# A change to a kernel

A Trainium2 kernel in Tile for eight cores. Each change is traced through the code before it is run; then its result is given, and at the end why.

## The inputs

From the reference program:

~~~python
D_MODEL = 1024
BATCH = 1
SEQ = 2048
DEPTH = 1
PLE_DIM = 256
D_RG = D_MODEL // 2
RG_BLOCKS = 8
RG_BLOCK = D_RG // RG_BLOCKS
CONV_WIDTH = 4
RG_C = 8.0
D_HG = D_MODEL // 2
HG_HEAD_DIM = 128
HG_HEADS = D_HG // HG_HEAD_DIM
HG_CHUNK = 64
D_MIX = D_RG + D_HG
D_IN = 2 * D_RG + 4 * D_HG
EPS = 1e-6
kernel_name = "hymba_style_rglru_hgrn2_block"
_drawn_inputs = setup_float32
def setup_float32(seed: int = 0) -> dict:
    key = jax.random.key(0)
    ks = jax.random.split(key, 20)
    f32 = jnp.float32
    nrm = lambda k, shape, scale: scale * jax.random.normal(k, shape, f32)
    u = jax.random.uniform(ks[10], (DEPTH, D_RG), f32, minval=0.9, maxval=0.999)
    s = u ** (1.0 / RG_C)
    rg_lambda = jnp.log(s) - jnp.log1p(-s)
    return {
        "x": jax.random.normal(ks[0], (BATCH, SEQ, D_MODEL), f32),
        "p": jax.random.normal(ks[1], (DEPTH, BATCH, SEQ, PLE_DIM), f32),
        "norm_mix_w": 1.0 + nrm(ks[2], (DEPTH, D_MODEL), 0.1),
        "w_in": nrm(ks[3], (DEPTH, D_MODEL, D_IN), D_MODEL ** -0.5),
        "conv_w": nrm(ks[4], (DEPTH, CONV_WIDTH, D_RG), CONV_WIDTH ** -0.5),
        "conv_b": nrm(ks[5], (DEPTH, D_RG), 0.01),
        "rg_wa": nrm(ks[6], (DEPTH, RG_BLOCKS, RG_BLOCK, RG_BLOCK), RG_BLOCK ** -0.5),
        "rg_ba": nrm(ks[7], (DEPTH, D_RG), 0.1),
        "rg_wx": nrm(ks[8], (DEPTH, RG_BLOCKS, RG_BLOCK, RG_BLOCK), RG_BLOCK ** -0.5),
        "rg_bx": nrm(ks[9], (DEPTH, D_RG), 0.1),
        "rg_lambda": rg_lambda,
        "hg_lb": nrm(ks[11], (DEPTH + 1, D_HG), 0.1),
        "hg_norm_w": 1.0 + nrm(ks[12], (DEPTH, HG_HEAD_DIM), 0.1),
        "w_out": nrm(ks[13], (DEPTH, D_MIX, D_MODEL), D_MIX ** -0.5),
        "ple_norm_w": 1.0 + nrm(ks[14], (DEPTH, D_MODEL), 0.1),
        "w_ple_gate": nrm(ks[15], (DEPTH, D_MODEL, D_MODEL), D_MODEL ** -0.5),
        "b_ple_gate": nrm(ks[16], (DEPTH, D_MODEL), 0.1),
        "w_ple_proj": nrm(ks[17], (DEPTH, PLE_DIM, D_MODEL), PLE_DIM ** -0.5),
        "final_norm_w": 1.0 + nrm(ks[18], (D_MODEL,), 0.1),
    }
def setup_float32(seed=0):
    import zlib
    import numpy as np
    out = dict(_drawn_inputs(seed))
    spreads = {}
    factors = {'conv_b': 2.691,
     'rg_ba': 8.0,
     'rg_bx': 7.498,
     'hg_lb': 8.0,
     'ple_norm_w': 3.428,
     'b_ple_gate': 3.397}
    for name, (base, spread) in spreads.items():
        noise = np.random.default_rng([zlib.crc32(name.encode()), seed]).standard_normal(out[name].shape)
        drawn = base * np.exp(spread * noise) if base else spread * noise
        out[name] = __import__('jax').numpy.asarray(drawn.astype(out[name].dtype))
    for name, factor in factors.items():
        out[name] = (out[name] * factor).astype(out[name].dtype)
    return out
def setup_inputs():
    return {k: jnp.asarray(v).astype(jnp.bfloat16) for k, v in setup_float32(0).items()}
~~~

## The kernel

This version passes the check below. Parts that the changes do not touch are left out, as marked.

~~~python
import math
import numpy as np
from concourse import bass, mybir
from concourse.libnrt import PhysicalAddress, get_fabric, logical_to_physical_core_id
AF = mybir.ActivationFunctionType
ALU = mybir.AluOpType
AX = mybir.AxisListType
BF = mybir.dt.bfloat16
F32 = mybir.dt.float32
def input_shard_spec():
    return {"p": (None, None, ("core_a", "core_b", "hbm"), None)}
NCOL = 80
# ... lines 13 to 22 left out
def kernel(tc, ins, outs):
    nc = tc.nc
    out = outs[0]
    with tc.sbuf_pool(name="sb", bufs=1) as sb, tc.sbuf_pool(name="wp", bufs=6) as wp, tc.psum_pool(
        name="ps", bufs=1
    ) as ps, tc.manual_schedule(
        engines={mybir.EngineType.PE, mybir.EngineType.Activation, mybir.EngineType.DVE, mybir.EngineType.Pool}
    ):
        _body(tc, nc, ins, out, sb, wp, ps)
def _body(tc, nc, ins, out, sb, wp, ps):
    V, S, G, T = nc.vector, nc.scalar, nc.gpsimd, nc.tensor
    ET = mybir.EngineType
    SHARE = {"tf": "A", "aa": "A", "h2_0": "A", "logf": "B", "uu": "B", "h2_1": "B", "bcs": "C", "y2": "C", "h1_0": "C", "dd": "D", "h1_1": "D", "tr": "xn", "h2w0": "xn", "dg": "F", "h2w1": "F", "m0": "kk", "hn0": "xc", "hn1": "ti", "hT0": "kmT", "hT1": "mlt", "ot0": "q", "hs": "xab", "hl": "D0"}
    def st(shape, dt, name):
        return sb.tile(shape, dt, name=name, tag=SHARE.get(name, name))
    def pj():
        return ps.tile([128, 512], F32, name="pj", tag="pj", bufs=4)
    def sm():
        return ps.tile([128, 512], F32, name="sm", tag="sm", bufs=2)
    def tp():
        return ps.tile([128, 1024], BF, name="tp", tag="tp", bufs=2)
    xs = st([128, 2, 1024], BF, "xs")
    xh = st([3, 1024], BF, "xh")
    psb = st([128, 2, 256], BF, "psb")
    wpj = st([128, 2, 1024], BF, "wpj")
    prow = st([57, 128], BF, "prow")
    tab = st([128, NCOL], F32, "tab")
    fwb = st([128, 1024], BF, "fwb")
    brow = st([1, 1024], BF, "brow")
    ctab = nc.inline_tensor(_core_table(), name="core_table")
    x = ins["x"][0]
    warm = st([128, 1], F32, "warm")
    V.memset(warm[:], 0.0)
    S.activation(out=warm[:], in_=warm[:], func=AF.Exp)
    pid = nc.sync.partition_id()
    for n in range(2):
        nc.sync.dma_start(out=xs[:, n, :], in_=x[bass.ds(pid * 256 + n * 128, 128), :])
    nc.sync.dma_start(out=xh[:], in_=x[bass.ds((pid * 256 + 2045) % 2048, 3), :])
    def rows(eng, lo, n, src):
        eng.dma_start(out=prow[lo : lo + n, :], in_=src)
    ident = st([128, 128], BF, "ident")
    mhalf = st([128, 4], F32, "mhalf")
    wbd = [st([128, 4, 128], BF, nm + "_bd") for nm in ("rg_wa", "rg_wx")]
    rows(S, 0, 8, ins["norm_mix_w"][0].rearrange("(k p) -> k p", p=128))
    rows(S, 8, 16, ins["conv_w"][0].rearrange("j (k p) -> (j k) p", p=128))
    rows(S, 24, 4, ins["conv_b"][0].rearrange("(k p) -> k p", p=128))
    rows(S, 36, 4, ins["rg_lambda"][0].rearrange("(k p) -> k p", p=128))
    rows(G, 40, 8, ins["hg_lb"][:, :].rearrange("a (k p) -> (a k) p", p=128))
    rows(G, 28, 4, ins["rg_ba"][0].rearrange("(k p) -> k p", p=128))
    rows(G, 32, 4, ins["rg_bx"][0].rearrange("(k p) -> k p", p=128))
    rows(G, 48, 1, ins["hg_norm_w"][:, :])
    rows(G, 49, 8, ins["ple_norm_w"][0].rearrange("(k p) -> k p", p=128))
    G.memset(ident[:], 1.0)
    G.affine_select(out=ident[:], in_=ident[:], compare_op=ALU.is_equal, fill=0.0, base=0, pattern=[[-1, 128]], channel_multiplier=1)
    dmy = st([128, 512], BF, "dmy")
    V.memset(dmy[:], 0.0)
    def keep_warm(cnt):
        for _ in range(cnt):
            a = pj()
            T.matmul(a[:], lhsT=dmy[:, 0:128], rhs=dmy[:], start=True, stop=True)
    V.memset(mhalf[:], -0.5)
    V.memset(wbd[0][:], 0.0)
    V.memset(wbd[1][:], 0.0)
    def wchunk(src, eng, gate=False):
        t = wp.tile([128, 8, 512], BF, name="wc", tag="wc")
        if gate:
            V.memset(t[:, 0, 0:1], 0.0)
        eng.dma_start(out=t[:], in_=src.rearrange("(k p) c -> p k c", p=128))
        return t
    w_in = ins["w_in"][0]
    W = {}
    def wload(key, idx):
        W[key] = wchunk(w_in[:, idx * 512 : (idx + 1) * 512], nc.sync)
    wload("f", 3)
    nc.sync.dma_start(out=psb[:], in_=ins["p"][0, 0].rearrange("(b p) d -> p b d", p=128))
    nc.sync.dma_start(out=tab[:], in_=ctab[bass.ds(pid, 1), :].to_broadcast([128, NCOL]))
    wload("xa", 0)
    for nm, t in zip(("rg_wa", "rg_wx"), wbd):
        src = ins[nm][0].rearrange("(b two) i j -> two i b j", two=2)
        for h in range(2):
            nc.sync.dma_start(out=t[h * 64 : h * 64 + 64, :, h * 64 : h * 64 + 64], in_=src[h])
    wload("v", 4)
    wload("q", 2)
    wload("g", 5)
    wload("ga", 1)
    nc.sync.dma_start(out=brow[:], in_=ins["b_ple_gate"][:, :])
    nc.sync.dma_start(out=wpj[:], in_=ins["w_ple_proj"][0].rearrange("(k p) c -> p k c", p=128))
    wo = [wchunk(ins["w_out"][0][:, 0:512], nc.sync)]
    ones_bf = st([128, 128], BF, "ones_bf")
    V.memset(ones_bf[:], 1.0)
    ones_f = st([128, 256], F32, "ones_f")
    V.memset(ones_f[:], 1.0)
    eps_t = st([128, 1], F32, "eps_t")
    V.memset(eps_t[:], 1e-6)
    lnsc = st([128, 1], F32, "lnsc")
    V.memset(lnsc[:], math.log(128.0**-0.5))
    lnhalf = st([128, 1], F32, "lnhalf")
    V.memset(lnhalf[:], math.log(0.5))
    tiny = st([128, 1], F32, "tiny")
    V.memset(tiny[:], 1e-36)
    cmask = st([128, 128], BF, "cmask")
    xT = st([128, 8, 260], BF, "xT")
    xn = st([128, 2, 1024], BF, "xn")
    xhn = st([3, 1024], BF, "xhn")
    junk = st([128, 1024], BF, "junk")
    junk2 = st([128, 1024], BF, "junk2")
    ss = st([128, 4], F32, "ss")
    rs = st([128, 4], F32, "rs")
# ... lines 131 to 140 stand in the diff
    G.affine_select(out=cmask[:], in_=cmask[:], compare_op=ALU.is_ge, fill=0.0, base=0, pattern=[[1, 128]], channel_multiplier=-1)
    PT = st([128, 2, 512], BF, "PT")
    G.memset(PT[:], 0.0)
    pc = st([128, 57], F32, "pc")
    nwb = st([128, 16], BF, "nwb")
    keep_warm(12)
    for n in range(2):
        V.tensor_scalar(xn[:, n, :], xs[:, n, :], rs[:, n : n + 1], None, ALU.mult)
        if n == 0:
            pcp = tp()
            T.transpose(pcp[:, 0:57], prow[:], ident[:57, :57])
            V.tensor_copy(pc[:], pcp[:, 0:57])
            V.tensor_copy(nwb[:, 0:8], pcp[:, 0:8])
# ... lines 154 to 160 stand in the diff
            T.transpose(d[:, kk_ * 128 : kk_ * 128 + 128], src[:, k * 128 : k * 128 + 128], ident[:])
        V.tensor_tensor(dst[:, 0:NV, :], ta[:, 0 : NV * 128].rearrange("p (k t) -> p k t", k=NV), nwb[:, wcol : wcol + NV].unsqueeze(2).to_broadcast([128, NV, 128]), ALU.mult)
        for k in range(NV, 8):
            S.activation(out=dst[:, k, :], in_=tb[:, (k - NV) * 128 : (k - NV) * 128 + 128], func=AF.Copy, scale=pc[:, pcb + k : pcb + k + 1])
    for n in range(2):
        trans_T(xT[:, :, 4 + n * 128 : 132 + n * 128], xn[:, n, :], 0)
        keep_warm(2)
# ... lines 168 to 178 stand in the diff
            for k in range(2):
                T.matmul(a[:], lhsT=pT[:, k, n * 128 : n * 128 + 128], rhs=wpj[:, k, hf * 512 : hf * 512 + 512], start=k == 0, stop=k == 1)
            S.activation(out=pp[:, n, hf * 512 : hf * 512 + 512], in_=a[:], func=AF.Copy, scale=0.5)
    lam = pc[:, 36:40]
    sp1 = st([128, 4], F32, "sp1")
    sp2 = st([128, 4], F32, "sp2")
    sp8n = st([128, 4], F32, "sp8n")
    sp1b = st([128, 4], F32, "sp1b")
    lbm = st([128, 4], F32, "lbm")
    lbe = st([128, 8], F32, "lbe")
    lA = st([128, 4], F32, "lA")
    lAn = st([128, 4], F32, "lAn")
    lB = st([128, 4], F32, "lB")
    hba = st([128, 8], F32, "hba")
    V.tensor_scalar(sp1[:], lam, -1.0, None, ALU.mult)
    V.tensor_tensor(sp2[:], sp1[:], lam, ALU.min)
    V.tensor_scalar(sp1[:], sp1[:], 0.0, None, ALU.max)
    V.tensor_tensor(lbm[:], pc[:, 40:44], pc[:, 44:48], ALU.max)
    V.tensor_tensor(lbe[:, 0:4], pc[:, 40:44], lbm[:], ALU.subtract)
    V.tensor_tensor(lbe[:, 4:8], pc[:, 44:48], lbm[:], ALU.subtract)
    V.tensor_scalar(hba[:], pc[:, 28:36], 0.5, None, ALU.mult)
    S.activation(out=lbe[:], in_=lbe[:], func=AF.Exp)
    S.activation(out=sp2[:], in_=sp2[:], func=AF.Exp)
    def params():
        V.tensor_tensor(lbm[:], lbe[:, 0:4], lbe[:, 4:8], ALU.add)
        V.reciprocal(lbm[:], lbm[:])
        V.tensor_tensor(lB[:], lbe[:, 4:8], lbm[:], ALU.mult)
        V.tensor_scalar(lA[:], lB[:], 0.5, None, ALU.mult)
        V.tensor_scalar(lAn[:], lB[:], -0.5, None, ALU.mult)
        V.tensor_tensor(lB[:], lbe[:, 0:4], lbm[:], ALU.mult)
        V.tensor_tensor(lB[:], lB[:], lA[:], ALU.add)
        V.tensor_copy(nwb[:, 8:16], pc[:, 49:57])
    def proj(key, pair):
        a = pj()
        for i in range(2):
            cb = pair * 2 + i
            for k in range(8):
                T.matmul(a[:, i * 256 : i * 256 + 256], lhsT=W[key][:, k, cb * 128 : cb * 128 + 128], rhs=xT[:, k, 4:260], start=k == 0, stop=k == 7)
# ... lines 217 to 232 stand in the diff
    ti = st([128, 4, 256], BF, "ti")
    trs = st([128, 4], F32, "trs")
    tf = st([128, 4, 256], F32, "tf")
# ... lines 236 to 264 stand in the diff
            cb = 2 * pr + i
            T.matmul(a[:, i * 256 : i * 256 + 256], lhsT=wbd[gi][:, cb, :], rhs=xc[:, cb, :], start=True, stop=True)
        for i in range(2):
            cb = 2 * pr + i
            if gi == 0:
# ... lines 270 to 327 stand in the diff
    ya = st([128, 4, 256], BF, "ya")
    m0 = st([128, 4, 128], F32, "m0")
    m01 = st([128, 4, 128], BF, "m01")
    m01a = st([128, 4, 128], F32, "m01a")
    ex1 = st([128, 8, 33], F32, "ex1")
    rx1 = st([128, 8, 33], F32, "rx1")
    ex1b = ex1[:].bitcast(BF)
    rx1b = rx1[:].bitcast(BF)
    ex2 = st([128, 8, 64], BF, "ex2")
    rx2 = st([128, 8, 64], BF, "rx2")
    exL = st([128, 4], F32, "exL")
    rxL = st([128, 8, 4], F32, "rxL")
    exH = st([128, 4], F32, "exH")
# ... lines 341 to 370 stand in the diff
        V.tensor_tensor(tmp[:], rxL[:].rearrange("p i b -> p b i").unsqueeze(2).to_broadcast([128, 4, 8, 8]), mm.unsqueeze(1).to_broadcast([128, 4, 8, 8]), ALU.mult)
        V.tensor_reduce(wr[:], tmp[:], AX.X, ALU.add)
# ... lines 373 to 390 stand in the diff
        gs = st([128, 4, 256], BF, "gs")
# ... lines 392 to 416 stand in the diff
                T.matmul(a[:, h * 128 + 64 : h * 128 + 128], lhsT=km[:, 2 * h + n, :], rhs=qm[:, 2 * h + n, 64:128], start=True, stop=True)
                T.matmul(a[0:64, h * 128 : h * 128 + 64], lhsT=km[:, 2 * h + n, 0:64], rhs=qm[:, 2 * h + n, 0:64], start=True, stop=True)
            av = a[:].rearrange("p (h c) -> p h c", h=4)
# ... lines 420 to 435 stand in the diff
                S.activation(out=junk[:, 0:128], in_=o[:, h * 128 : h * 128 + 128], func=AF.Square, scale=128.0**-0.5, accum_out=v[:, h : h + 1])
# ... lines 437 to 450 stand in the diff
            ons.append(on)
        def yb_block(n):
            t0 = tp()
            for h in range(4):
                T.transpose(t0[:, h * 128 : h * 128 + 128], ons[n][:, h * 128 : h * 128 + 128], ident[:])
            V.scalar_tensor_tensor(yb[:, n], t0[:, 0:512].rearrange("p (h c) -> p h c", h=4), pc[:, 48:49], gs[:, :, n * 128 : n * 128 + 128], ALU.mult, ALU.mult)
        acc = {}
        def wout(n, hf, part):
            if part == 0:
                acc[n, hf] = pj()
            a = acc[n, hf]
            for k in range(4):
# ... lines 463 to 479 stand in the diff
        def h1_adds(n):
            h1, sst = h1s[n], ssts[n]
            for hf in range(2):
                V.tensor_tensor(h1[:, hf * 512 : hf * 512 + 512], acc[n, hf][:], xs[:, n, hf * 512 : hf * 512 + 512], ALU.add)
                S.activation(out=junk[:, 0:512], in_=h1[:, hf * 512 : hf * 512 + 512], func=AF.Square, scale=1.0 / 32.0, accum_out=sst[:, hf : hf + 1])
        def h1_norm(n):
            h1, sst, rst = h1s[n], ssts[n], rsts[n]
            G.tensor_scalar(rst[:, 0:1], sst[:, 0:1], sst[:, 1:2], 1e-6, ALU.add, ALU.add)
            G.tensor_tensor(rst[:, 0:1], rst[:, 0:1], mhalf[:, 0:1], ALU.pow)
            hn = st([128, 1024], BF, f"hn{n}")
            V.tensor_scalar(hn[:], h1[:], rst[:, 0:1], None, ALU.mult)
            return hn
        def h1_block(n):
            h1_adds(n)
            return h1_norm(n)
        def tr_block(n, hn):
            hT = st([128, 8, 128], BF, f"hT{n}")
            trans_T(hT, hn, 8)
            return hT
        def gate_mm(n, hf, hT, quarters=1, lo=0, hi=None):
            res = []
            w = 512 // quarters
            for qd in range(lo, quarters if hi is None else hi):
                a = pj()
                T.matmul(a[:, 0:w], lhsT=ones_bf[0:1, :], rhs=brow[:, hf * 512 + qd * w : hf * 512 + qd * w + w], start=True, stop=False)
                for k in range(8):
                    T.matmul(a[:, 0:w], lhsT=hT[:, k, :], rhs=wg[hf][:, k, qd * w : qd * w + w], start=False, stop=k == 7)
                res.append(a)
            return res
        def h1p(n):
            G.tensor_tensor(h1s[n][:], h1s[n][:], pp[:, n, :], ALU.add)
        def fin(n, hf, res):
            h1, h2, sst = h1s[n], h2s[n], ssts[n]
            w = 512 // len(res)
            for qd, a in enumerate(res):
                cs = slice(hf * 512 + qd * w, hf * 512 + qd * w + w)
                tg = sb.tile([128, 512], BF, name="tg", tag="tg", bufs=2)
                S.activation(out=tg[:, 0:w], in_=a[:, 0:w], func=AF.Tanh, scale=0.5)
                g2 = sb.tile([128, 512], BF, name="g2", tag="g2", bufs=2)
                V.tensor_tensor(g2[:, 0:w], tg[:, 0:w], pp[:, n, cs], ALU.mult)
                V.tensor_tensor(h2[:, cs], g2[:, 0:w], h1[:, cs], ALU.add)
                S.activation(out=junk[:, 0:w], in_=h2[:, cs], func=AF.Square, scale=1.0 / 32.0, accum_out=sst[:, 2 + hf + qd : 3 + hf + qd])
        def outp(n):
            h2, sst, rst = h2s[n], ssts[n], rsts[n]
            G.tensor_scalar(rst[:, 1:2], sst[:, 2:3], sst[:, 3:4], 1e-6, ALU.add, ALU.add)
# ... lines 525 to 544 stand in the diff
                r = arm.logical % 8
                p0 = PhysicalAddress.from_phys(logical_to_physical_core_id(arm.logical - r, 0))
                if r:
                    mask = fab.get_dma_mask(pa.rid, int(pa.se_id), p0.rid, int(p0.se_id))
                    for pc_ in range(pieces):
                        ps_ = slice(pc_ * w, pc_ * w + w)
                        sem = cc.sems[sb0 + pc_ * 2 + (0 if r < 4 else 1)]
                        cc.remote_dma(full[ps_, r - 1, n, :], ot[ps_, :], remote_sem=sem, pid=p0.pnc, routing_id=p0.rid, dma_engine_mask=mask)
                else:
                    cc.wait_entry_barrier(synchronizes=[full[:, :, n, :]])
                    nc.sync.dma_start(out=oblk[:, 0, :], in_=ot[:])
                    for pc_ in range(pieces):
                        ps_ = slice(pc_ * w, pc_ * w + w)
                        cc.wait_inc(cc.sems[sb0 + pc_ * 2], 3 * 16, acquire=[full[ps_, 0:3, n, :]])
# ... lines 559 to 586 stand in the diff
        a11 = gate_mm(1, 1, hT1, 2)
        fin(1, 0, a10)
        fin(1, 1, a11)
        ot1 = outp(1)
        send(1, ot1)
~~~

## The check

Each version is built for the chip and then run in the instruction-level simulator with its race detector on. The run must end, and the outputs must be finite and agree with the reference within bounds. A version can fail by a data race, a semaphore race, a deadlock, NaN or inf, wrong values, a read of memory that it has not written, or a refusal by the build. The simulator fills memory that was never written with NaN and refuses most reads of bytes that still belong to an earlier tile. Tile gives a tile its slot at its first write; tiles of one tag take their slots in the order in which the code first writes them, while other ready work may be reordered; a deadlock over slots is found when the kernel is built. The race detector takes semaphore waits and drains, with what follows from them, as order. Queue order serves between TensorE's matmuls and transposes, except in the row-tile case below; on another engine it does not order a compute instruction's write after an earlier compute instruction's read, whatever the distance. It also counts as data races, when nothing orders them, two engines on one PSUM bank and 32-partition quadrant, reads included; two matmuls from different row tiles of one tiling mode into one bank and quadrant; and two Pool instructions in which different Q7 cores both read or both write the same 16 partitions, the cores being counted from each operand's start partition. A wait on an engine's compute instruction covers its earlier compute instructions. Most reads of SBUF or PSUM bytes last written under another tensor's name are refused, padding included.

## Change 1, to the kernel above

~~~diff
--- before.py
+++ after.py
@@ -131,10 +131,12 @@
     def rstd(dst, src, np_):
         G.tensor_scalar(dst, src, 1.0 / 1024.0, 1e-6, ALU.mult, ALU.add)
         G.tensor_tensor(dst, dst, mhalf[:np_, 0:1], ALU.pow)
-    S.activation(out=junk[:], in_=xs[:, 0, :], func=AF.Square, accum_out=ss[:, 0:1])
-    rstd(rs[:, 0:1], ss[:, 0:1], 128)
-    V.tensor_tensor_reduce(out=junk2[:], in0=xs[:, 1, :], in1=xs[:, 1, :], op0=ALU.mult, op1=ALU.add, scale=1.0, scalar=0.0, accum_out=ss[:, 1:2])
-    rstd(rs[:, 1:2], ss[:, 1:2], 128)
+    ss2 = st([128, 4], F32, "ss2")
+    for n in range(2):
+        S.activation(out=junk[:, 0:512], in_=xs[:, n, 0:512], func=AF.Square, scale=1.0 / 32.0, accum_out=ss[:, n : n + 1])
+        V.tensor_tensor_reduce(out=junk2[:, 0:512], in0=xs[:, n, 512:1024], in1=xs[:, n, 512:1024], op0=ALU.mult, op1=ALU.add, scale=1.0 / 1024.0, scalar=0.0, accum_out=ss2[:, n : n + 1])
+        G.tensor_scalar(rs[:, n : n + 1], ss[:, n : n + 1], ss2[:, n : n + 1], 1e-6, ALU.add, ALU.add)
+        G.tensor_tensor(rs[:, n : n + 1], rs[:, n : n + 1], mhalf[:, 0:1], ALU.pow)
     S.activation(out=junk[:3, :], in_=xh[:], func=AF.Square, accum_out=ss[:3, 2:3])
     rstd(rs[:3, 2:3], ss[:3, 2:3], 3)
     G.memset(cmask[:], 1.0)
@@ -154,7 +156,8 @@
     NV = 5
     def trans_T(dst, src, wcol):
         pcb = 0 if wcol == 0 else 49
-        ta, tb = tp(), tp()
+        ta = tp()
+        tb = ps.tile([128, 1024], BF, name="tb", tag="sm", bufs=2)
         for k in range(8):
             d = ta if k < NV else tb
             kk_ = k if k < NV else k - NV
@@ -168,11 +171,6 @@
     V.tensor_scalar(xhn[:], xh[:], rs[:3, 2:3], None, ALU.mult)
     pT = st([128, 2, 256], BF, "pT")
     pp = st([128, 2, 1024], BF, "pp")
-    t0 = tp()
-    for k in range(2):
-        for n in range(2):
-            T.transpose(t0[:, k * 256 + n * 128 : k * 256 + n * 128 + 128], psb[:, n, k * 128 : k * 128 + 128], ident[:])
-    ppt = t0
     def ppmm(n):
         for hf in range(2):
             a = pj()
@@ -217,16 +215,19 @@
         return a
     def c2(a):
         return a[:].rearrange("p (c t) -> p c t", c=2)
-    t0 = tp()
-    t0v = t0[:, 0:32].rearrange("p (k t) -> p k t", k=8)
-    for k in range(8):
-        T.transpose(t0v[:, k, 0:3], xhn[:, k * 128 : k * 128 + 128], ident[:3, :3])
-    V.scalar_tensor_tensor(xT[:, :, 1:4], t0v[:, :, 0:3], tab[:, 0:1], nwb[:, 0:8].unsqueeze(2).to_broadcast([128, 8, 3]), ALU.mult, ALU.mult)
+    def halo():
+        t0 = tp()
+        t0v = t0[:, 0:32].rearrange("p (k t) -> p k t", k=8)
+        for k in range(8):
+            T.transpose(t0v[:, k, 0:3], xhn[:, k * 128 : k * 128 + 128], ident[:3, :3])
+        V.scalar_tensor_tensor(xT[:, :, 1:4], t0v[:, :, 0:3], tab[:, 0:1], nwb[:, 0:8].unsqueeze(2).to_broadcast([128, 8, 3]), ALU.mult, ALU.mult)
+        t1 = tp()
+        for k in range(2):
+            for n in range(2):
+                T.transpose(t1[:, k * 256 + n * 128 : k * 256 + n * 128 + 128], psb[:, n, k * 128 : k * 128 + 128], ident[:])
+        return t1
     params()
-    V.tensor_copy(pT[:], ppt[:, 0:512].rearrange("p (k t) -> p k t", k=2))
     dg = st([128, 16, 128], BF, "dg")
-    for i in range(16):
-        V.tensor_scalar(dg[:, i, :], ident[:], pc[:, 8 + i : 9 + i], None, ALU.mult)
     xc = st([128, 4, 256], BF, "xc")
     xab = st([128, 4, 260], BF, "xab")
     tr = st([128, 4, 256], F32, "tr")
@@ -236,29 +237,53 @@
     kk = st([128, 4, 256], BF, "kk")
     logf = st([128, 4, 256], F32, "logf")
     bcs = st([128, 4, 256], F32, "bcs")
+    dd = st([128, 8, 128], F32, "dd")
+    bmid = st([128, 8], F32, "bmid")
+    e1 = st([128, 8, 128], BF, "e1")
+    e2 = st([128, 8, 128], BF, "e2")
+    vv = st([128, 2, 512], BF, "vv")
+    km = e2
+    kkv = kk[:].rearrange("p h (n t) -> p (h n) t", n=2)
+    bv = bcs[:].rearrange("p h (n t) -> p (h n) t", n=2)
     for pr in range(2):
         a = proj("f", pr)
         S.activation(out=tf[:, 2 * pr : 2 * pr + 2, :], in_=c2(a), func=AF.Tanh, scale=0.5)
-    for h in range(4):
+        if pr == 0:
+            t1 = halo()
+            V.tensor_copy(pT[:], t1[:, 0:512].rearrange("p (k t) -> p k t", k=2))
+    for i in range(16):
+        V.tensor_scalar(dg[:, i, :], ident[:], pc[:, 8 + i : 9 + i], None, ALU.mult)
+    def lnf(h):
         S.activation(out=logf[:, h, :], in_=tf[:, h, :], func=AF.Ln, scale=lA[:, h : h + 1], bias=lB[:, h : h + 1])
         G.tensor_scalar(kk[:, h, :], tf[:, h, :], lAn[:, h : h + 1], lA[:, h : h + 1], ALU.mult, ALU.add)
-    S.activation(out=sp2[:], in_=sp2[:], func=AF.Ln, bias=1.0)
-    S.activation(out=warm[:], in_=warm[:], func=AF.Exp)
-    for cb in range(4):
+    def scanf(h):
+        V.tensor_tensor_scan(bcs[:, h, :], ones_f[:], logf[:, h, :], 0.0, ALU.mult, ALU.add)
+    def xaproj(cb):
         a = pj()
         for k in range(8):
             T.matmul(a[:, 0:259], lhsT=W["xa"][:, k, cb * 128 : cb * 128 + 128], rhs=xT[:, k, 1:260], start=k == 0, stop=k == 7)
         V.tensor_copy(xab[:, cb, 0:259], a[:, 0:259])
-        V.tensor_tensor_scan(bcs[:, cb, :], ones_f[:], logf[:, cb, :], 0.0, ALU.mult, ALU.add)
-    for pr in range(2):
+    def conv(pr):
         a = sm()
         for i in range(2):
             cb = 2 * pr + i
             for j in range(4):
                 T.matmul(a[:, i * 256 : i * 256 + 256], lhsT=dg[:, 4 * j + cb, :], rhs=xab[:, cb, j : j + 256], start=j == 0, stop=j == 3)
+        return a
+    def xcevac(pr, a):
         for i in range(2):
             cb = 2 * pr + i
             S.activation(out=xc[:, cb, :], in_=a[:, i * 256 : i * 256 + 256], func=AF.Identity, bias=pc[:, 24 + cb : 25 + cb])
+    def ddh(hh):
+        o4 = slice(hh * 4, hh * 4 + 4)
+        V.tensor_copy(bmid[:, o4], bv[:, o4, 63])
+        V.tensor_tensor(dd[:, o4, :], bv[:, o4, :], bmid[:, o4].unsqueeze(2).to_broadcast([128, 4, 128]), ALU.subtract)
+    def e2h(hh):
+        o4 = slice(hh * 4, hh * 4 + 4)
+        S.activation(out=e2[:, o4, :], in_=dd[:, o4, :], func=AF.Exp, scale=-1.0)
+    def kmh(hh):
+        o4 = slice(hh * 4, hh * 4 + 4)
+        V.tensor_tensor(km[:, o4, :], kkv[:, o4, :], e2[:, o4, :], ALU.mult)
     def gates(pr, gi):
         a = sm()
         for i in range(2):
@@ -270,58 +295,73 @@
                 S.activation(out=tr[:, cb, :], in_=a[:, i * 256 : i * 256 + 256], func=AF.Tanh, scale=0.5, bias=hba[:, cb : cb + 1], accum_out=trs[:, cb : cb + 1])
             else:
                 S.activation(out=ti[:, cb, :], in_=a[:, i * 256 : i * 256 + 256], func=AF.Tanh, scale=0.5, bias=hba[:, 4 + cb : 5 + cb])
-    vv = st([128, 2, 512], BF, "vv")
-    def vproj(n):
-        a = pj()
-        for k in range(8):
+    def vmm(a, n, klo, khi):
+        for k in range(klo, khi):
             T.matmul(a[:], lhsT=xT[:, k, 4 + n * 128 : 132 + n * 128], rhs=W["v"][:, k, :], start=k == 0, stop=k == 7)
-        return a
+    for h in range(4):
+        lnf(h)
+    S.activation(out=sp2[:], in_=sp2[:], func=AF.Ln, bias=1.0)
+    xaproj(0)
+    scanf(0)
+    xaproj(1)
+    scanf(1)
+    ddh(0)
+    ca = conv(0)
+    xaproj(2)
+    scanf(2)
+    xaproj(3)
+    scanf(3)
+    xcevac(0, ca)
+    ca = conv(1)
+    ddh(1)
+    S.activation(out=warm[:], in_=warm[:], func=AF.Exp)
+    e2h(0)
+    xcevac(1, ca)
+    e2h(1)
     V.tensor_tensor(sp1b[:], sp1[:], sp2[:], ALU.add)
     V.tensor_scalar(sp8n[:], sp1b[:], -4.0, None, ALU.mult)
-    dd = st([128, 8, 128], F32, "dd")
-    bmid = st([128, 4, 2], F32, "bmid")
-    e1 = st([128, 8, 128], BF, "e1")
-    e2 = st([128, 8, 128], BF, "e2")
-    bv = bcs[:].rearrange("p h (n t) -> p h n t", n=2)
-    V.tensor_copy(bmid[:], bv[:, :, :, 63])
-    for hh in range(2):
-        o4 = slice(hh * 4, hh * 4 + 4)
-        V.tensor_tensor(dd[:, o4, :], bcs[:].rearrange("p h (n t) -> p (h n) t", n=2)[:, o4, :], bmid[:].rearrange("p h n -> p (h n)")[:, o4].unsqueeze(2).to_broadcast([128, 4, 128]), ALU.subtract)
-        S.activation(out=e2[:, o4, :], in_=dd[:, o4, :], func=AF.Exp, scale=-1.0)
-    km = e2
-    kkv = kk[:].rearrange("p h (n t) -> p (h n) t", n=2)
-    V.tensor_tensor(km[:, 0:4, :], kkv[:, 0:4, :], e2[:, 0:4, :], ALU.mult)
+    kmh(0)
     fac = st([128, 7, 4], F32, "fac")
-    V.tensor_tensor(fac[:, 0, :], bcs[:, :, 255], bmid[:, :, 0], ALU.subtract)
-    V.tensor_tensor(fac[:, 1, :], bcs[:, :, 255], bmid[:, :, 1], ALU.subtract)
-    V.tensor_copy(fac[:, 2, :], bmid[:, :, 0])
-    V.tensor_copy(fac[:, 3, :], bmid[:, :, 1])
-    V.tensor_tensor(fac[:, 4, :], bcs[:, :, 127], bmid[:, :, 0], ALU.subtract)
-    V.tensor_tensor(fac[:, 6, :], bmid[:, :, 1], bcs[:, :, 127], ALU.subtract)
+    bm2 = bmid[:].rearrange("p (h n) -> p h n", n=2)
+    V.tensor_tensor(fac[:, 0, :], bcs[:, :, 255], bm2[:, :, 0], ALU.subtract)
+    V.tensor_tensor(fac[:, 1, :], bcs[:, :, 255], bm2[:, :, 1], ALU.subtract)
+    V.tensor_copy(fac[:, 2, :], bm2[:, :, 0])
+    V.tensor_copy(fac[:, 3, :], bm2[:, :, 1])
+    V.tensor_tensor(fac[:, 4, :], bcs[:, :, 127], bm2[:, :, 0], ALU.subtract)
+    V.tensor_tensor(fac[:, 6, :], bm2[:, :, 1], bcs[:, :, 127], ALU.subtract)
     V.tensor_copy(fac[:, 5, :], bcs[:, :, 255])
-    V.tensor_tensor(km[:, 4:8, :], kkv[:, 4:8, :], e2[:, 4:8, :], ALU.mult)
-    av0 = vproj(0)
+    kmh(1)
+    av0 = pj()
+    vmm(av0, 0, 0, 4)
+    gates(0, 0)
+    vmm(av0, 0, 4, 8)
+    gates(1, 0)
     S.activation(out=fac[:], in_=fac[:], func=AF.Exp)
-    for pr in range(2):
-        gates(pr, 0)
     t0 = tp()
     for i in range(8):
         T.transpose(t0[:, i * 128 : i * 128 + 128], km[:, i, :], ident[:])
     kmT = st([128, 8, 128], BF, "kmT")
+    V.tensor_copy(vv[:, 0, :], av0[:])
     V.tensor_copy(kmT[:], t0[:].rearrange("p (i t) -> p i t", i=8))
-    V.tensor_copy(vv[:, 0, :], av0[:])
+    av1 = pj()
+    vmm(av1, 1, 0, 4)
+    gates(0, 1)
+    vmm(av1, 1, 4, 8)
+    gates(1, 1)
     M = []
     def mstate(n, m):
         for h in range(4):
             T.matmul(m[:, h * 128 : h * 128 + 128], lhsT=kmT[:, 2 * h + n, :], rhs=vv[:, n, h * 128 : h * 128 + 128], start=True, stop=True)
         M.append(m)
-    for pr in range(2):
-        gates(pr, 1)
     mstate(0, ps.tile([128, 512], F32, name="m0ps", tag="tp", bufs=2))
-    av1 = vproj(1)
+    aq = [proj("q", 0)]
+    mstate(1, sm())
+    aq.append(proj("q", 1))
     y2 = st([128, 4, 256], F32, "y2")
     ty = y2
     ix = ti
+    ix2 = st([128, 4, 256], BF, "ix2")
+    ixc = st([128, 4], F32, "ixc")
     aa = st([128, 4, 256], F32, "aa")
     mlt = st([128, 4, 256], BF, "mlt")
     uu = st([128, 4, 256], BF, "uu")
@@ -341,30 +381,28 @@
     rxH = st([128, 8, 4], F32, "rxH")
     full = st([128, 7, 2, 1024], BF, "full")
     groups = [list(range(8))]
-    with tc.collective(replica_groups=groups, shared_outs=[rx1[:], rx2[:], rxL[:], rxH[:], full[:]], sems=16) as cc:
+    with tc.collective(replica_groups=groups, shared_outs=[rx1[:], rx2[:], rxL[:], rxH[:], full[:]], sems=20) as cc:
         V.scalar_tensor_tensor(exL[:], trs[:], 256.0, sp8n[:], ALU.add, ALU.mult)
         V.scalar_tensor_tensor(y2[:], tr[:], 1.0, sp1b[:].unsqueeze(2).to_broadcast([128, 4, 256]), ALU.add, ALU.mult)
-        V.tensor_tensor(m0[:], M[0][:].rearrange("p (h v) -> p h v", h=4), fac[:, 0, :].unsqueeze(2).to_broadcast([128, 4, 128]), ALU.mult)
-        V.scalar_tensor_tensor(ix[:], ti[:], 1.0, xc[:], ALU.add, ALU.mult)
         V.tensor_copy(vv[:, 1, :], av1[:])
         inc = cc.remote_dma_broadcast_einops(rxL[:], exL[:], remote_sem=cc.sems[2], repeat="R p f -> S p R f")
         cc.wait_inc(cc.sems[2], inc, acquire=[rxL[:]])
         S.activation(out=aa[:], in_=y2[:], func=AF.Exp, scale=-4.0)
         S.activation(out=ty[:], in_=y2[:], func=AF.Tanh, scale=2.0)
-        for h in range(4):
-            S.activation(out=m01a[:, h, :], in_=M[0][:, h * 128 : h * 128 + 128], func=AF.Copy, scale=fac[:, 4, h : h + 1])
-            G.tensor_scalar(m01[:, h, :], m01a[:, h, :], fac[:, 6, h : h + 1], None, ALU.mult)
         lns = ty
         S.activation(out=lns[:], in_=ty[:], func=AF.Ln, bias=tiny[:])
         S.activation(out=mlt[:], in_=lns[:], func=AF.Exp, scale=0.5, bias=lnhalf[:])
-        mstate(1, sm())
-        aq = [proj("q", 0), proj("q", 1)]
+        V.tensor_tensor(m0[:], M[0][:].rearrange("p (h v) -> p h v", h=4), fac[:, 0, :].unsqueeze(2).to_broadcast([128, 4, 128]), ALU.mult)
+        V.scalar_tensor_tensor(ix[:], ti[:], 1.0, xc[:], ALU.add, ALU.mult)
         for h in range(4):
             V.scalar_tensor_tensor(ex1b[:, 2 * h : 2 * h + 2, 0:64], M[1][:, h * 128 : h * 128 + 128].rearrange("p (v c) -> p v c", v=2), fac[:, 1, h : h + 1], m0[:, h, :].rearrange("p (v c) -> p v c", v=2), ALU.mult, ALU.add)
         V.tensor_copy(ex1[:, :, 32].rearrange("p (h v) -> p h v", v=2), fac[:, 5, :].unsqueeze(2).to_broadcast([128, 4, 2]))
         inc = cc.remote_dma_broadcast_einops(rx1[:], ex1[:], remote_sem=cc.sems[0], rearrange="R p S f -> S p R f")
         cc.wait_inc(cc.sems[0], inc, acquire=[rx1[:]])
         wo.append(wchunk(ins["w_out"][0][:, 512:1024], nc.sync, gate=True))
+        V.scalar_tensor_tensor(ix2[:], aa[:], 1.0, ix[:], ALU.add, ALU.mult)
+        V.scalar_tensor_tensor(ixc[:], aa[:, :, 0], tab[:, 0:1], ix[:, :, 0], ALU.mult, ALU.mult)
+        V.tensor_tensor(ix2[:, :, 0], ixc[:], ix[:, :, 0], ALU.add)
         tmp = st([128, 4, 8, 8], F32, "tmp")
         mm = tab[:, 8:72].rearrange("p (j i) -> p j i", j=8)
         wr = st([128, 4, 8], F32, "wr")
@@ -373,18 +411,24 @@
         V.tensor_tensor(wr[:], wr[:], tab[:, 72:80].unsqueeze(1).to_broadcast([128, 4, 8]), ALU.add)
         S.activation(out=wr[:], in_=wr[:], func=AF.Exp)
         S.activation(out=e1[:], in_=dd[:], func=AF.Exp, bias=lnsc[:])
+        V.tensor_scalar(mlt[:, :, 0], mlt[:, :, 0], tab[:, 0:1], tab[:, 1:2], ALU.mult, ALU.add)
+        V.tensor_tensor(uu[:], ix2[:], mlt[:], ALU.mult)
+        hs = st([128, 4, 256], BF, "hs")
+        hl = st([128, 4, 256], F32, "hl")
+        for cb in range(4):
+            V.tensor_tensor_scan(hl[:, cb, :], aa[:, cb, :], uu[:, cb, :], 0.0, ALU.mult, ALU.add)
+        V.tensor_copy(exH[:], hl[:, :, 255])
+        inc = cc.remote_dma_broadcast_einops(rxH[:], exH[:], remote_sem=cc.sems[3], repeat="R p f -> S p R f")
+        cc.wait_inc(cc.sems[3], inc, acquire=[rxH[:]])
         sch = st([128, 8, 64], F32, "sch")
-        def prefix(lo, hi):
-            for c in range(lo, hi):
-                V.scalar_tensor_tensor(sch[:, c + 1, :], sch[:, c, :], rx1[:, c, 32:33], rx1b[:, c, 0:64], ALU.mult, ALU.add)
         V.memset(sch[:, 0, :], 0.0)
-        prefix(0, 7)
+        for c in range(7):
+            V.scalar_tensor_tensor(sch[:, c + 1, :], sch[:, c, :], rx1[:, c, 32:33], rx1b[:, c, 0:64], ALU.mult, ALU.add)
         V.tensor_copy(ex2[:], sch[:])
         inc = cc.remote_dma_broadcast_einops(rx2[:], ex2[:], remote_sem=cc.sems[1], rearrange="R p S f -> S p R f")
         cc.wait_inc(cc.sems[1], inc, acquire=[rx2[:]])
-        V.scalar_tensor_tensor(mlt[:], aa[:], 1.0, mlt[:], ALU.add, ALU.mult)
-        V.tensor_scalar(mlt[:, :, 0], mlt[:, :, 0], tab[:, 0:1], tab[:, 1:2], ALU.mult, ALU.add)
-        V.tensor_tensor(uu[:], ix[:], mlt[:], ALU.mult)
+        wg = [wchunk(ins["w_ple_gate"][0][:, i * 512 : (i + 1) * 512], nc.sync, gate=True) for i in range(2)]
+        nc.sync.dma_start(out=fwb[:], in_=ins["final_norm_w"][:].unsqueeze(0).to_broadcast([128, 1024]))
         S0 = st([128, 2, 4, 128], BF, "S0")
         sin = rx2[:].rearrange("p (h v) c -> p h (v c)", v=2)
         q = st([128, 4, 256], BF, "q")
@@ -392,25 +436,25 @@
         ga = st([128, 4, 256], BF, "ga")
         for pr in range(2):
             S.activation(out=q[:, 2 * pr : 2 * pr + 2, :], in_=c2(aq[pr]), func=AF.Silu)
+        for h in range(4):
+            S.activation(out=m01a[:, h, :], in_=M[0][:, h * 128 : h * 128 + 128], func=AF.Copy, scale=fac[:, 4, h : h + 1])
+            G.tensor_scalar(m01[:, h, :], m01a[:, h, :], fac[:, 6, h : h + 1], None, ALU.mult)
         qm = e1
         V.tensor_tensor(qm[:], q[:].rearrange("p h (n t) -> p (h n) t", n=2), e1[:], ALU.mult)
-        hs = st([128, 4, 256], BF, "hs")
-        hl = st([128, 4, 256], F32, "hl")
-        for cb in range(4):
-            V.tensor_tensor_scan(hl[:, cb, :], aa[:, cb, :], uu[:, cb, :], 0.0, ALU.mult, ALU.add)
-        V.tensor_copy(exH[:], hl[:, :, 255])
-        inc = cc.remote_dma_broadcast_einops(rxH[:], exH[:], remote_sem=cc.sems[3], repeat="R p f -> S p R f")
-        cc.wait_inc(cc.sems[3], inc, acquire=[rxH[:]])
-        wg = [wchunk(ins["w_ple_gate"][0][:, i * 512 : (i + 1) * 512], nc.sync, gate=True) for i in range(2)]
-        nc.sync.dma_start(out=fwb[:], in_=ins["final_norm_w"][:].unsqueeze(0).to_broadcast([128, 1024]))
         for pr in range(2):
-            a = proj("g", pr)
-            S.activation(out=gs[:, 2 * pr : 2 * pr + 2, :], in_=c2(a), func=AF.Silu)
-        a = proj("ga", 0)
-        S.activation(out=ga[:, 0:2, :], in_=c2(a), func=AF.Silu)
+            a = proj("ga", pr)
+            S.activation(out=ga[:, 2 * pr : 2 * pr + 2, :], in_=c2(a), func=AF.Silu)
+        a = proj("g", 0)
+        S.activation(out=gs[:, 0:2, :], in_=c2(a), func=AF.Silu)
         for h in range(4):
             S.activation(out=S0[:, 0, h, :], in_=sin[:, h, :], func=AF.Copy, scale=fac[:, 2, h : h + 1])
-        ppmm(0)
+        V.tensor_tensor(wr[:], wr[:], rxH[:].rearrange("p i b -> p b i"), ALU.mult)
+        hin = st([128, 4], F32, "hin")
+        V.tensor_reduce(hin[:], wr[:], AX.X, ALU.add)
+        def ya_block(cb):
+            V.tensor_tensor_scan(hs[:, cb, :], aa[:, cb, :], uu[:, cb, :], hin[:, cb : cb + 1], ALU.mult, ALU.add)
+            V.tensor_tensor(ya[:, cb, :], hs[:, cb, :], ga[:, cb, :], ALU.mult)
+        ya_block(0)
         for n in range(2):
             a = pj()
             for h in range(4):
@@ -420,16 +464,21 @@
             pv = PT[:, n, :].rearrange("p (h c) -> p h c", h=4)
             V.tensor_tensor(pv[:, :, 64:128], av[:, :, 64:128], cmask[:, 64:128].unsqueeze(1).to_broadcast([128, 4, 64]), ALU.mult)
             V.tensor_tensor(pv[0:64, :, 0:64], av[0:64, :, 0:64], cmask[0:64, 0:64].unsqueeze(1).to_broadcast([64, 4, 64]), ALU.mult)
+        a = proj("g", 1)
+        S.activation(out=gs[:, 2:4, :], in_=c2(a), func=AF.Silu)
         for h in range(4):
-            V.scalar_tensor_tensor(S0[:, 1, h, :], sin[:, h, :], fac[:, 3, h : h + 1], m01[:, h, :], ALU.mult, ALU.add)
-        ppmm(1)
+            V.tensor_scalar(S0[:, 1, h, :], sin[:, h, :], fac[:, 3, h : h + 1], None, ALU.mult)
+        ya_block(1)
         yb = st([128, 2, 4, 128], BF, "yb")
         os_, hsq, ons = [], [], []
         for n in range(2):
             o = sm()
             for h in range(4):
-                T.matmul(o[:, h * 128 : h * 128 + 128], lhsT=PT[:, n, h * 128 : h * 128 + 128], rhs=vv[:, n, h * 128 : h * 128 + 128], start=True, stop=False)
-                T.matmul(o[:, h * 128 : h * 128 + 128], lhsT=qm[:, 2 * h + n, :], rhs=S0[:, n, h, :], start=False, stop=True)
+                oh = o[:, h * 128 : h * 128 + 128]
+                T.matmul(oh, lhsT=PT[:, n, h * 128 : h * 128 + 128], rhs=vv[:, n, h * 128 : h * 128 + 128], start=True, stop=False)
+                if n:
+                    T.matmul(oh, lhsT=qm[:, 2 * h + n, :], rhs=m01[:, h, :], start=False, stop=False)
+                T.matmul(oh, lhsT=qm[:, 2 * h + n, :], rhs=S0[:, n, h, :], start=False, stop=True)
             os_.append(o)
             v = sb.tile([128, 4], F32, name="hsq", tag="hsq", bufs=2)
             for h in range(4):
@@ -437,14 +486,6 @@
             G.tensor_scalar(v[:], v[:], 1e-6, None, ALU.add)
             G.tensor_tensor(v[:], v[:], mhalf[:], ALU.pow)
             hsq.append(v)
-        a = proj("ga", 1)
-        S.activation(out=ga[:, 2:4, :], in_=c2(a), func=AF.Silu)
-        V.tensor_tensor(wr[:], wr[:], rxH[:].rearrange("p i b -> p b i"), ALU.mult)
-        hin = st([128, 4], F32, "hin")
-        V.tensor_reduce(hin[:], wr[:], AX.X, ALU.add)
-        def ya_block(cb):
-            V.tensor_tensor_scan(hs[:, cb, :], aa[:, cb, :], uu[:, cb, :], hin[:, cb : cb + 1], ALU.mult, ALU.add)
-            V.tensor_tensor(ya[:, cb, :], hs[:, cb, :], ga[:, cb, :], ALU.mult)
         def on_block(n):
             on = sb.tile([128, 512], BF, name="on", tag="on", bufs=2)
             V.tensor_tensor(on[:].rearrange("p (h v) -> p h v", h=4), os_[n][:].rearrange("p (h v) -> p h v", h=4), hsq[n][:].unsqueeze(2).to_broadcast([128, 4, 128]), ALU.mult)
@@ -463,17 +504,15 @@
                 l = ya[:, k, n * 128 : n * 128 + 128] if part == 0 else yb[:, n, k, :]
                 kk_ = k + 4 * part
                 T.matmul(a[:], lhsT=l, rhs=wo[hf][:, kk_, :], start=kk_ == 0, stop=kk_ == 7)
-        ya_block(0)
-        ya_block(1)
+        ya_block(2)
+        ya_block(3)
         on_block(0)
-        ya_block(2)
         on_block(1)
-        ya_block(3)
         fab = get_fabric()
         h1s, h2s, ssts, rsts = [], [], [], []
         for n in range(2):
             h1s.append(st([128, 1024], F32, f"h1_{n}"))
-            h2s.append(st([128, 1024], F32, f"h2_{n}"))
+            h2s.append(st([128, 1024], BF, f"h2_{n}"))
             ssts.append(st([128, 5], F32, f"sst{n}"))
             rsts.append(st([128, 2], F32, f"rst{n}"))
         hTs = []
@@ -525,20 +564,17 @@
             if True:
                 G.tensor_tensor(rst[:, 1:2], rst[:, 1:2], sst[:, 4:5], ALU.add)
             G.tensor_tensor(rst[:, 1:2], rst[:, 1:2], mhalf[:, 0:1], ALU.pow)
-            h2w = st([128, 1024], F32, f"h2w{n}")
+            ot = st([128, 1024], BF, f"ot{n}")
+            h2w = st([128, 1024], BF, f"h2w{n}")
             for hf in range(2):
                 cs = slice(hf * 512, hf * 512 + 512)
                 V.tensor_tensor(h2w[:, cs], h2[:, cs], fwb[:, cs], ALU.mult)
-            ot = st([128, 1024], BF, f"ot{n}")
-            c0 = 0 if n == 0 else 384
-            if c0:
-                S.activation(out=ot[:, 0:c0], in_=h2w[:, 0:c0], func=AF.Copy, scale=rst[:, 1:2])
-            V.tensor_scalar(ot[:, c0:1024], h2w[:, c0:1024], rst[:, 1:2], None, ALU.mult)
+            V.tensor_scalar(ot[:], h2w[:], rst[:, 1:2], None, ALU.mult)
             return ot
         def send(n, ot):
-            pieces = 2 if n == 0 else 4
+            pieces = 4
             w = 128 // pieces
-            sb0 = 4 if n == 0 else 8
+            sb0 = 4 + 8 * n
             oblk = out[0].rearrange("(r n p) d -> n p r d", r=8, n=2)[n]
             for arm in tc.SwitchCoreId(n=128, engines=[ET.Pool, ET.SP]):
                 pa = arm.pa
@@ -559,28 +595,30 @@
                         cc.wait_inc(cc.sems[sb0 + pc_ * 2 + 1], 4 * 8, acquire=[full[ps_, 3:7, n, :]])
                         nc.sync.dma_start(out=oblk[ps_, 1:8, :], in_=full[ps_, :, n, :])
         wout(0, 0, 0)
+        wout(0, 1, 0)
         yb_block(0)
-        wout(0, 1, 0)
+        wout(1, 0, 0)
+        wout(0, 0, 1)
         yb_block(1)
-        wout(0, 0, 1)
         wout(0, 1, 1)
         h1_adds(0)
         hn0 = h1_norm(0)
-        wout(1, 0, 0)
         wout(1, 0, 1)
+        wout(1, 1, 0)
+        ppmm(0)
         hT0 = tr_block(0, hn0)
-        wout(1, 1, 0)
         wout(1, 1, 1)
         h1_adds(1)
         h1p(0)
         a00 = gate_mm(0, 0, hT0)
         hn1 = h1_norm(1)
+        a01 = gate_mm(0, 1, hT0, 2, 0, 1)
         fin(0, 0, a00)
-        a01 = gate_mm(0, 1, hT0, 2, 0, 1)
+        ppmm(1)
         hT1 = tr_block(1, hn1)
         a01 += gate_mm(0, 1, hT0, 2, 1, 2)
+        fin(0, 1, a01)
         h1p(1)
-        fin(0, 1, a01)
         a10 = gate_mm(1, 0, hT1)
         ot0 = outp(0)
         send(0, ot0)
~~~

### Trace

**Step 1. The diff in order.**
- Input norm: new `ss2`. Each block's square sum is split between Scalar (`junk[:, 0:512]`) and Vector (`junk2[:, 0:512]`), and Pool adds them.
- `trans_T`: `tb` moves from PSUM tag `tp` to tag `sm`.
- The early `psb` transposes and the halo transposes move into `halo()`, called after `proj("f", 0)`. The `dg` build moves after both f projections.
- `bmid` becomes `[128, 8]`. The scans, conv, `dd`, `e2` and `km` are split into helpers and interleaved.
- `vproj` becomes `vmm`, split into k 0..3 and k 4..7 around `gates`. `mstate(1, sm())` and both q projections move before the collective.
- Collective: `sems=16` becomes 20, with `ix2` and `ixc` new. The h scan and `rxH` exchange move before the prefix, and the `wg` loads and `fwb` move up.
- `m01` becomes a separate matmul term, `ga` comes before `g`, and the `ya_block` calls move.
- `h2`, `h2w` become BF. `send` uses 4 pieces for both n, with `sb0 = 4 + 8 * n`.
- The tail order of `wout`, `ppmm`, `fin` changes.

**Step 2. Input norm.** Scalar squares with scale 1/32, so `ss` holds the sum over 512 columns divided by 1024. Vector applies `scale=1.0 / 1024.0` to the other 512, into `ss2`. Pool computes `ss + ss2 + 1e-6`, then the power -0.5. Columns n = 0 and 1 of both tiles are written before they are read, and every operand is in SBUF. The halo row still uses unscaled `ss[:3, 2:3]` with `rstd`, which divides by 1024. The arithmetic agrees.

**Step 3. PSUM tags early on.** `tb` is 1024 × 2 = 2048 bytes, one bank, the same as `sm`. Two `trans_T` calls take two `sm` slots, each read by the Scalar copies that follow. Tag `tp` carries `pcp`, two `ta`, then `t0` and `t1` of `halo()`. At most two are live, since each is read before the next but one is written.

**Step 4. Is `xT[:, :, 1:4]` ready for its reader?** `halo()` runs at `pr == 0`. `proj` reads `xT[:, k, 4:260]`, disjoint from it. `xaproj(0)` reads `1:260` and is traced after the halo write. `pT` is copied from `t1` before `ppmm`. Nothing is open here.

**Step 5. Scan and `dd`.** `bv` is `(h n) t`, so `ddh(0)` covers indices 0..3, which are heads 0 and 1. It is traced after `scanf(0)` and `scanf(1)`. `ddh(1)` covers heads 2 and 3, after `scanf(3)`. Column 63 of each 128 block is the same midpoint as before, and `bm2` gives `[:, :, n]` back for `fac`. `e2h(0)`, `e2h(1)` read finished halves, and `kmh` follows each. `dg` is built before `conv(0)`.

**Step 6. The v projection and its evacuation.** The order in the new text is:

`av0 = pj()`, `vmm(av0, 0, 0, 4)`, `gates(0, 0)`, `vmm(av0, 0, 4, 8)`, `gates(1, 0)`. The gates write `sm` banks, so the group open in `av0` keeps its written-bits: the Trainium skill's PSUM page confines a first matmul's clear to the bank it writes. Then `V.tensor_copy(vv[:, 0, :], av0[:])` writes half 0 of `vv`.

Next, `av1 = pj()` is filled by two `vmm` calls, n = 1, around `gates(0, 1)`. No copy out of `av1` follows there. The next lines are `gates(1, 1)`, `M = []` and the definition of `mstate`.

**Step 7. Who writes the operands of the two `mstate` calls?** The function body is
`T.matmul(m[:, h * 128 : h * 128 + 128], lhsT=kmT[:, 2 * h + n, :], rhs=vv[:, n, h * 128 : h * 128 + 128], ...)`.

For n = 0, h = 0..3, it reads `vv[:, 0, 0:128]` to `vv[:, 0, 384:512]`, all written by the copy in step 6. `kmT` is written too.

For n = 1 the call is now `aq = [proj("q", 0)]`, `mstate(1, sm())`, `aq.append(proj("q", 1))`. With h = 0 it reads `kmT[:, 1, :]`, written, and `vv[:, 1, 0:128]`. With h = 3 it reads `vv[:, 1, 384:512]`. Which line writes `vv[:, 1, :]`? The only one is `V.tensor_copy(vv[:, 1, :], av1[:])`, an unchanged line inside the `with tc.collective` block, after `exL` and `y2`. The old call of `mstate(1, sm())` stood below it; the new call stands above it.

Could an unseen line write it? The hunk from the gates to `uu` is printed without a gap and contains the declaration `vv = st([128, 2, 512], BF, "vv")`, the copy of half 0 and no other write. The lines left out lie before that declaration or after the collective's start, so none can stand between it and this call.

Could scheduling help? Tile draws dependencies from accesses already traced. When the four matmuls are traced, half 1 has no writer, so no read-after-write edge exists. The later copy becomes a write after a read and is made to wait for the matmuls. The order is thus fixed the wrong way round, with PE and Vector both listed in `manual_schedule`.

**Step 8. What do those bytes hold?** `vv` has tag `vv`, which `SHARE` gives to no other name, so no earlier tile supplies data. Half 1 is 512 BF values on every partition that this version has not written. The simulator keeps NaN there. The result would go into `M[1]`, then `ex1b` and the broadcast, but the improper read comes before all that.

**Step 9. Remaining places, briefly.** The decay algebra: at t = 0 the new product is `(aa*tab0 + 1)*ix * (mlt*tab0 + tab1)`. If `tab0` is a 0/1 flag and `tab1` is 0 wherever `tab0` is 1 (the table's lines are left out), it equals the old form for both values of `tab0`. At t > 0 it is the same product regrouped.

Semaphores: n = 0 uses 4..11 and n = 1 uses 12..19, and `sems=20` covers both. Pieces are 32 partitions.

Output: `S0[:, 1]` loses `m01`, and the extra matmul `qm × m01` adds it back in the same group, with `start=False` and only the last one stopping.

Weight slots: the eighth to tenth chunks replace xa, v and q, whose matmuls are all traced earlier.

Tail `pj` slots: before `ppmm(1)` only `a01`'s first half is live. The two `ppmm` tiles and the second half make four. Each tile is released by an earlier line, so no cycle shows.

**Step 10. Weighing.** The one certain fault is `mstate(1, sm())` taking `vv[:, 1, :]` before `V.tensor_copy(vv[:, 1, :], av1[:])`. It does not depend on timing, and in the code it comes before the first exchange. A data race is not the likely form, because the copy is ordered after the matmuls. The forecast is a read of never-written memory; NaN from the fill is the same fault under another report, and the next most likely label.

Verdict before the run: it reads memory that it has not written, or goes out of bounds (chance of passing: 3 in 100).

### Result

The version read memory that it had not written, or went out of bounds.

~~~text
concourse.bass_interp.WorkerFailure: Worker process crashed during simulation: 1 (exit code 1), 2 (exit code 1), 3 (exit code 1), 4 (exit code 1), 5 (exit code 1), 6 (exit code 1), 7 (exit code 1), 8 (exit code 1)
Worker 1 raised RuntimeError: Attempt to read data for sbuf tensor vv_311 (id: 71) accessed memory that's uninitialized
(The other workers' errors are in this exception's `raised`, and on stderr.)
~~~

## Trying a fix

Step 7 found this fault: the message's `vv_311` is `vv`, whose half 1 `mstate(1, sm())` reads before `V.tensor_copy(vv[:, 1, :], av1[:])`. To keep the early `mstate` call, the repair must supply that copy earlier; directly after `vmm(av1, 1, 4, 8)` the group is complete.

~~~diff
--- before.py
+++ after.py
@@ -348,4 +348,5 @@
     gates(0, 1)
     vmm(av1, 1, 4, 8)
+    V.tensor_copy(vv[:, 1, :], av1[:])
     gates(1, 1)
     M = []
@@ -385,5 +386,4 @@
         V.scalar_tensor_tensor(exL[:], trs[:], 256.0, sp8n[:], ALU.add, ALU.mult)
         V.scalar_tensor_tensor(y2[:], tr[:], 1.0, sp1b[:].unsqueeze(2).to_broadcast([128, 4, 256]), ALU.add, ALU.mult)
-        V.tensor_copy(vv[:, 1, :], av1[:])
         inc = cc.remote_dma_broadcast_einops(rxL[:], exL[:], remote_sem=cc.sems[2], repeat="R p f -> S p R f")
         cc.wait_inc(cc.sems[2], inc, acquire=[rxL[:]])
~~~

Both halves of `vv` are now written before their matmuls, so Tile has a writer to wait for. The copy adds no tile and frees the `av1` bank before the q projections, so four `pj` slots still suffice. Vector's queue gains no cycle, because the projection needs nothing later on Vector. A hidden second fault remains possible in the reordered exchanges, the BF `h2` and the 20 semaphores; none shows in the printed code. Chance of passing: 85 in 100.

The patched version passed the check.

The run confirms that the read of unwritten memory is gone and no second fault shows; the patched version was not run on a chip. The patch cures the fault: the matmuls now have a writer to wait for. It keeps `mstate(1, sm())` and both q projections ahead of the collective, and adds no order beyond the copy that this read needs. In Vector's queue the copy now precedes the `exL` and `y2` operations.

## Why change 1 failed

The deciding rule is the check's, a read of memory that the version has not written; the code supplies the order. Before the change, `mstate(1, sm())` stood below the copy out of `av1`, and that place alone protected it.

A chip would be harmed (not run): no line puts v into half 1 before the matmuls, so `M[1]`, then `ex1b` and the state broadcast to every core, would be built from leftover bytes.

The trace in hindsight. The forecast was right, by the true cause. Steps 6 and 7 decided it.

Step 7 is false in one place: "contains the declaration `vv = st([128, 2, 512], BF, "vv")`". That hunk only deletes this line; the declaration is added in the preceding hunk, just after `e2`. The lines between the two hunks are printed and write no `vv`, so the conclusion stands.

The result settles which report comes first: an uninitialized read, not NaN. Step 9's flag argument rested on left-out table lines; the patched version keeps the regrouped decay lines, so the check accepts them.

To carry over. When a consumer call is hoisted past unchanged lines, list each slice it reads, per loop index, and find that slice's writer above the new position; a write to another half of the same tile does not count.
